# A change to a kernel

A Trainium2 kernel in Tile. Each change is traced through the code before it is run; then its result is given, and at the end why.

## The inputs

From the reference program:

~~~python
D_MODEL = 1024
BATCH = 1
SEQ = 256
DEPTH = 1
D_FF = 2816
A_HEADS = 8
A_HEAD_DIM = 64
A_WIDTH = A_HEADS * A_HEAD_DIM
MOBA_BLOCK = 256
MOBA_TOPK = 3
Q_CHUNK = 64
G_GROUPS = 8
G_CHUNK = 128
G_WIDTH = 512
G_GROUP_DIM = G_WIDTH // G_GROUPS
IN_WIDTH = 3 * A_WIDTH + 2 * G_WIDTH
N_BRANCHES = 2
EPS = 1e-6
kernel_name = "hybrid_moba_gmlp_macaron_block"
_drawn_inputs = setup_inputs
def setup_inputs(seed: int = 0) -> dict:
    key = jax.random.key(seed)
    ks = jax.random.split(key, 24)
    L, D = DEPTH, D_MODEL
    def w(k, shape, fan_in, mult=1.0):
        return jax.random.normal(k, shape, jnp.float32) * (mult * fan_in ** -0.5)
    def gain(k, shape):
        return 1.0 + 0.05 * jax.random.normal(k, shape, jnp.float32)
    def bias(k, shape, s=0.02):
        return s * jax.random.normal(k, shape, jnp.float32)
    return {
        "x": jax.random.normal(ks[0], (BATCH, SEQ, D), jnp.float32),
        "ffn1_norm": gain(ks[1], (L, D)),
        "ffn1_w_gate": w(ks[2], (L, D, D_FF), D),
        "ffn1_w_up": w(ks[3], (L, D, D_FF), D),
        "ffn1_w_down": w(ks[4], (L, D_FF, D), D_FF),
        "mix_norm": gain(ks[5], (L, D)),
        "w_in": w(ks[6], (L, D, IN_WIDTH), D),
        "gmlp_ln_g": gain(ks[7], (L, G_WIDTH)),
        "gmlp_ln_b": bias(ks[8], (L, G_WIDTH)),
        "gmlp_w_s": w(ks[9], (L, G_GROUPS, G_CHUNK, G_CHUNK), G_CHUNK, 0.5),
        "gmlp_b_s": 1.0 + bias(ks[10], (L, G_GROUPS, G_CHUNK), 0.05),
        "w_branch_attn": w(ks[11], (L, A_WIDTH, D), A_WIDTH),
        "w_branch_gmlp": w(ks[12], (L, G_WIDTH, D), G_WIDTH),
        "w_gate": w(ks[13], (L, D, N_BRANCHES * D), D),
        "b_gate": bias(ks[14], (L, N_BRANCHES * D)),
        "w_out": w(ks[15], (L, D, D), D),
        "ffn2_norm": gain(ks[16], (L, D)),
        "ffn2_w_gate": w(ks[17], (L, D, D_FF), D),
        "ffn2_w_up": w(ks[18], (L, D, D_FF), D),
        "ffn2_w_down": w(ks[19], (L, D_FF, D), D_FF),
        "final_norm": gain(ks[20], (D,)),
    }
def setup_inputs(seed=0):
    import zlib
    import numpy as np
    out = dict(_drawn_inputs(seed))
    spreads = {}
    factors = {'gmlp_ln_g': 8.0,
     'gmlp_ln_b': 34.678,
     'gmlp_b_s': 3.592,
     'b_gate': 8.0,
     'ffn2_norm': 3.061}
    for name, (base, spread) in spreads.items():
        noise = np.random.default_rng([zlib.crc32(name.encode()), seed]).standard_normal(out[name].shape)
        drawn = base * np.exp(spread * noise) if base else spread * noise
        out[name] = __import__('jax').numpy.asarray(drawn.astype(out[name].dtype))
    for name, factor in factors.items():
        out[name] = (out[name] * factor).astype(out[name].dtype)
    return out
~~~

## The kernel

This version passes the check below.

~~~python
from contextlib import ExitStack
import numpy as np
import concourse.bass as bass
import concourse.tile as tile
from concourse import mybir
from concourse._compat import with_exitstack
from concourse.masks import make_identity
F32 = mybir.dt.float32
F32R = mybir.dt.float32r
BF16 = mybir.dt.bfloat16
AF = mybir.ActivationFunctionType
ALU = mybir.AluOpType
AX = mybir.AxisListType
PSUM = bass.MemoryType.PSUM
P = 128
D = 1024
S = 256
NT = S // P
DFF = 2816
KB = D // P
FB = DFF // P
HEADS = 8
HD = 64
AW = HEADS * HD
GG = 8
GW = 512
EPS = 1e-6
UC = 256
CH = 256
NC = DFF // CH
FIRST = 2
RING = 5
RAW = 7
DEEP = RING - 1
ALONE = RING - 2
PAIRED = RING - 3
SEVEN = (0, 2, 4, 6)
REST = [k for k in range(FB) if k // 2 not in SEVEN]
PLAIN = len(REST) // 2
WARM = 17
@with_exitstack
def block_kernel(ctx, tc, t, out):
    nc = tc.nc
    consts = ctx.enter_context(tc.tile_pool(name="consts", bufs=1))
    rawp = ctx.enter_context(tc.tile_pool(name="rawp", bufs=RAW))
    sump = ctx.enter_context(tc.tile_pool(name="sump", bufs=2))
    wp = ctx.enter_context(tc.tile_pool(name="wp", bufs=RING))
    act = ctx.enter_context(tc.tile_pool(name="act", bufs=1))
    tmp = ctx.enter_context(tc.tile_pool(name="tmp", bufs=2))
    small = ctx.enter_context(tc.tile_pool(name="small", bufs=4))
    psum = ctx.enter_context(tc.tile_pool(name="psum", bufs=8, space=PSUM))
    dram = ctx.enter_context(tc.tile_pool(name="dram", bufs=1, space=bass.MemoryType.DRAM))
    def bank(name):
        return psum.tile([P, 512], F32, tag="ps", name=name)
    def by_32(x):
        return x.rearrange("p (q t) -> p q t", t=32)
    def h_block(c):
        return h[:, c // 4, :, c % 4 * 32:(c % 4 + 1) * 32]
    ROW = S + 2 * CH
    front = act.tile([P, 2 * FB * S], F32, tag="aT", name="front")
    def load_front(queue, k, end, c0=0, c1=ROW):
        a, b = KB * (k + c0 > 0) + k * ROW + c0, KB + (end - 1) * ROW + c1
        queue.dma_start(front[:, a:b], t["first"][:, a:b])
    load_front(nc.sync, 0, 1, 0, S + CH)
    load_front(nc.scalar, 0, 1, S + CH, ROW)
    load_front(nc.sync, 1, 2)
    ident = consts.tile([P, P], F32, name="ident")
    make_identity(nc, ident)
    nhalf = consts.tile([P, 1], F32, name="nhalf")
    nc.vector.memset(nhalf, -0.5)
    eps = consts.tile([P, 1], F32, name="eps")
    nc.vector.memset(eps, EPS)
    ones = consts.tile([P, P], F32R, name="ones")
    nc.scalar.activation(ones, ident, AF.Identity, scale=0.0, bias=1.0)
    warm = small.tile([P, 1], F32, tag="warm", name="warm", bufs=1)
    nc.scalar.activation(warm, nhalf, AF.Silu)
    zeros = act.tile([P, S], BF16, tag="ws", name="zeros")
    nc.vector.memset(zeros, 0.0)
    wps = bank("warm")
    for i in range(WARM):
        nc.tensor.matmul(wps[:, :S], zeros[:, :P], zeros, start=True, stop=True)
    units = []
    def add_units(name, n):
        first = len(units)
        units.extend((name, i) for i in range(n))
        return first
    f1 = add_units("f1", 2 * NC)
    f1d = []
    for n in range(PLAIN):
        if n < len(SEVEN):
            f1d.append((len(units), n))
            units.extend([("f1s", n, "single"), ("f1s", n, "sums")])
        f1d.append((len(units), None))
        units.append(("f1d", n))
    mq, mk, mgv = (len(units) + i for i in range(3))
    units.extend((name, i) for i in range(2) for name in ("q", "k", "gv"))
    mu, mv = (add_units(name, 2) for name in ("u", "v"))
    mg = add_units("gate", 8)
    mb = len(units)
    units.extend([("bg", 0), ("ba", 0), ("bg", 1), ("ba", 1)])
    mo = add_units("out", 4)
    f2 = add_units("f2", 2 * NC)
    f2d = []
    for i in range(FB // 2):
        f2d.append(len(units))
        units.extend([("f2d", i, "single"), ("f2d", i, "sums")] if i in SEVEN else [("f2d", i)])
    def kind(i):
        return units[i][2] if len(units[i]) > 2 else None
    parts, raws = {}, {}
    fetched, done_to = [2 * FIRST], [2 * FIRST]
    hold = [None]
    def unit_tile(i):
        a, b = t[units[i][0]].shape[2:]
        shape = {"single": [P, 3, 2, 512], "sums": [P, 4, 2, 512]}.get(kind(i), [P, a, 2, b])
        parts[i] = wp.tile(shape, F32R, tag="w", name=f"w{i}")
    def half(i, hf):
        a = t[units[i][0]].shape[2]
        return slice(hf * a // 2, (hf + 1) * a // 2)
    def fetch_to(n):
        while fetched[0] < min(n, hold[0] or n, 2 * len(units)):
            i, hf = divmod(fetched[0], 2)
            fetched[0] += 1
            if kind(i) == "sums":
                continue
            name, u = units[i][:2]
            _, p, a, b = t[name].shape
            raws[i, hf] = rawp.tile([P, a // 2, b], F32, tag="raw", name=f"raw{i}_{hf}")
            nc.sync.dma_start(raws[i, hf], t[name][u][:, half(i, hf), :])
    def split_half(later=False):
        i, hf = divmod(done_to[0], 2)
        if hf == 0:
            unit_tile(i)
        fetch_to(done_to[0] + RAW)
        done_to[0] += 1
        if kind(i):
            return quarters(i, hf)
        w, sl = parts[i], half(i, hf)
        return split(w[:, sl, 0, :], w[:, sl, 1, :], raws.pop((i, hf)), later)
    def quarters(i, hf):
        w = parts[i]
        if kind(i) == "single":
            r = raws[i, hf].rearrange("p one (n c) -> p (one n) c", c=512)
            r, to = (r, w[:, 1:3]) if hf else (r[:, :1], w[:, :1])
        else:
            if hf == 0:
                (a, b), (c, d) = ([r[:, 0, n:n + 512] for n in (0, 512)] for r in [raws.pop((i - 1, k)) for k in range(2)])
                for k in range(2):
                    raws[i, k] = sump.tile([P, 2, 512], F32, tag="sum", name=f"sum{i}_{k}")
                first, second = raws[i, 0], raws[i, 1]
                nc.vector.tensor_add(first[:, 0], a, b)
                nc.vector.tensor_add(first[:, 1], b, d)
                nc.vector.tensor_add(second[:, 0], first[:, 0], d)
                nc.vector.tensor_add(second[:, 1], second[:, 0], c)
            r, to = raws.pop((i, hf)), w[:, 2 * hf:2 * hf + 2]
        return split(to[:, :, 0, :], to[:, :, 1, :], r)
    def split_to(n):
        while done_to[0] < 2 * min(n, len(units)):
            split_half()
        fetch_to(done_to[0] + RAW)
    def unit(i, ahead=PAIRED):
        split_to(i + 1 + ahead)
        return parts[i]
    def mm_high(ps, st, both, first, last):
        nc.tensor.matmul(ps, st, both.rearrange("p two n -> p (two n)"), start=first, stop=last)
    def mm_low(ps, st, both):
        n = both.shape[-1]
        nc.tensor.matmul(ps[:, n:], st, both[:, 0, :], start=False, stop=False)
    def by_passes(sides, ks=range(KB), K=KB):
        for k in ks:
            if k < K - 1:
                for ps, of in sides:
                    (sh, _), both = of(k)
                    mm_high(ps, sh, both, k == 0, False)
        for k in ks:
            for ps, of in sides:
                (_, sl), both = of(k)
                mm_low(ps, sl, both)
        if K - 1 in ks:
            for ps, of in sides:
                (sh, _), both = of(K - 1)
                mm_high(ps, sh, both, False, True)
    def mm3(ps, st, mv_, first, last):
        (sh, sl), (mh, ml) = st, mv_
        nc.tensor.matmul(ps, sh, mh, start=first, stop=False)
        nc.tensor.matmul(ps, sh, ml, start=False, stop=False)
        nc.tensor.matmul(ps, sl, mh, start=False, stop=last)
    def split(hi, lo, src, later=False):
        nc.scalar.copy(hi, src)
        def rest():
            nc.vector.tensor_sub(lo, src, hi.bitcast(F32))
        return rest if later else rest()
    def alloc_T(name, tags):
        return [act.tile([P, 4, 2, S], F32R, tag=tag, name=f"{name}{c}") for c, tag in enumerate(tags)]
    def both_of(nT, k):
        return nT[k // 4][:, k % 4]
    def block_of(nT, k):
        return both_of(nT, k)[:, 0, :], both_of(nT, k)[:, 1, :]
    def in_order():
        return tc.manual_schedule(engines={mybir.EngineType.DVE, mybir.EngineType.Activation})
    squares = {}
    def square(two, pair, name, tag=None):
        if pair == 0:
            squares[name] = act.tile([P, KB, S], F32, tag=tag, name=f"sq{name}")
        to = squares[name][:, 2 * pair:2 * pair + 2, :]
        if len(two.shape) == 4:
            to = to.rearrange("p b (q t) -> p b q t", t=32)
        nc.scalar.activation(to, two, AF.Square, scale=D ** -0.5)
    def token_sums(name, engine=nc.vector):
        sq = squares[name]
        for n in (4, 2, 1):
            engine.tensor_add(sq[:, :n, :], sq[:, :n, :], sq[:, n:2 * n, :])
    def sum_parts(name):
        sq = squares[name]
        squares[name] = tmp.tile([P, 2, S], F32R, tag="hg", name=f"sqp{name}")
        split(squares[name][:, 0, :], squares[name][:, 1, :], sq[:, 0, :])
    def token_factors(name):
        ps = bank(f"sums{name}")
        nc.tensor.matmul(ps, ones, squares.pop(name).rearrange("p two n -> p (two n)"), start=True, stop=True)
        ms = small.tile([P, NT], F32, tag="ms", name=f"ms{name}")
        for j in range(NT):
            so_far = EPS
            for q in range(2):
                own = tmp.tile([P, P], BF16, tag="own", name=f"own{name}{j}{q}", bufs=1)
                to = ms[:, j:j + 1] if q else small.tile([P, 1], F32, tag="ms1", name=f"ms1{name}{j}")
                nc.vector.tensor_tensor_reduce(own, ps[:, q * S + j * P:q * S + (j + 1) * P], ident, 1.0, so_far,
                                               op0=ALU.mult, op1=ALU.add, accum_out=to)
                so_far = to
        r = small.tile([P, NT], F32, tag="rstd", name=f"rstd{name}")
        nc.gpsimd.tensor_tensor(r, ms, nhalf.to_broadcast([P, NT]), op=ALU.pow)
        return [r[:, j:j + 1] for j in range(NT)]
    HALVES = ((0, 512), (512, 512))
    def high_part(nT, c, gain):
        nc.scalar.activation(by_32(block_of(nT, c)[0]), h_block(c), AF.Identity, scale=gain[:, c:c + 1])
    def low_part(nT, c, gain):
        hi, low = block_of(nT, c)
        nc.vector.scalar_tensor_tensor(by_32(low), h_block(c), gain[:, c:c + 1], by_32(hi).bitcast(F32),
                                       op0=ALU.mult, op1=ALU.subtract)
    def down_features(i0, n_units, both_of_k, scale, gain, nT, name, free, near, behind):
        acc = [bank(f"acc{name}{c}") for c in range(KB)]
        K = 2 * n_units
        def blocks(cs, ks):
            def of(c):
                def at(k):
                    w, sl = parts[i0 + k // 2], slice(c * P, (c + 1) * P)
                    return (w[:, k % 2, 0, sl], w[:, k % 2, 1, sl]), both_of_k(k)
                return at
            by_passes([(acc[c], of(c)) for c in cs], ks, K)
        far = n_units - near
        for i in range(far):
            unit(i0 + i, ALONE if i == far - 1 else PAIRED)
            for cs in ((range(4), range(4, 6), range(6, KB)) if i == 0 else (range(KB),)):
                blocks(cs, (2 * i, 2 * i + 1))
            for then in behind[i:i + 1]:
                then()
        lows = []
        for c in range(KB):
            blocks([c], range(2 * far, K))
            for q in range(2):
                nc.vector.scalar_tensor_tensor(h_block(c), by_32(acc[c][:, q * S:(q + 1) * S]), scale, h_block(c),
                                               op0=ALU.mult, op1=ALU.add)
            high_part(nT, c, gain)
            if c:
                low_part(nT, c - 1, gain)
            if c in (4, KB - 1):
                lows.append(split_half(True))
            if c % 2:
                pair = h[:, c // 4, :, (c - 1) % 4 * 32:(c % 4 + 1) * 32]
                square(pair.rearrange("p q (b t) -> p b q t", t=32), c // 2, name, free)
        low_part(nT, KB - 1, gain)
        for rest in lows:
            rest()
        token_sums(name)
        sum_parts(name)
    def product(banks, name, key, st, w, last):
        first = key not in banks
        if first:
            banks[key] = bank(f"acc{name}" + "_".join(map(str, key)))
        mm3(banks[key], st, w, first, last)
    def seven(name, at, i, tokens_of, acc, shared, ahead=DEEP):
        a, b, d = tokens_of(2 * i, 0), tokens_of(2 * i + 1, 0), tokens_of(2 * i + 1, 1)
        last = i == SEVEN[-1]
        def of(w, n):
            return w[:, n, 0, :], w[:, n, 1, :]
        def form(n):
            return tuple(hidden.forms[i][:, n, two, :] for two in range(2))
        w = unit(at, ahead)
        product(shared, name, (1,), a, of(w, 0), last)
        product(acc, name, (0, 0), b, of(w, 1), False)
        product(acc, name, (0, 512), form(3), of(w, 2), False)
        w = unit(at + 1, ahead)
        product(shared, name, (5,), form(0), of(w, 0), last)
        product(shared, name, (7,), form(1), of(w, 1), last)
        product(shared, name, (6,), form(2), of(w, 2), last)
        product(acc, name, (1, 0), d, of(w, 3), False)
    def settle_seven(name, shared, scale, hh):
        p1, p5, p6, p7 = (shared[n,] for n in (1, 5, 6, 7))
        both = sump.tile([P, 2, 512], F32, tag="sum", name=f"both{name}")
        m, u = both[:, 0], both[:, 1]
        def add(x, by, j, c0):
            to = hh[:, j, c0:c0 + 512]
            nc.vector.scalar_tensor_tensor(to, x, by, to, op0=ALU.mult, op1=ALU.add)
        nc.scalar.copy(u, p1)
        add(p1, scale, 0, 0)
        nc.vector.tensor_add(u, p6, u)
        nc.vector.tensor_add(m, p7, u)
        add(m, scale, 1, 0)
        def rest():
            nc.vector.tensor_add(u, p5, u)
            add(u, -scale, 0, 512)
            nc.vector.tensor_add(m, p5, m)
            add(m, -scale, 1, 512)
        return rest
    def down(at, part_of, scale, hh, name, done, cuts, behind):
        acc, shared = {}, {}
        K = 2 * len(at)
        near = K - 4
        def add(ps, j, c0, n):
            sl = slice(c0, c0 + n)
            nc.vector.scalar_tensor_tensor(hh[:, j, sl], ps, scale, hh[:, j, sl], op0=ALU.mult, op1=ALU.add)
        def tokens_of(k, j):
            return tuple(p[:, j * P:(j + 1) * P] for p in part_of(k))
        def ends(j, c0, k):
            return k == (K - 1 if (c0, 512) in cuts[j] else near - 1)
        for i in range(len(at) - 2):
            if i in SEVEN:
                seven(name, at[i], i, tokens_of, acc, shared)
                if i == SEVEN[-1]:
                    settle_seven(name, shared, scale, hh)()
            else:
                w = unit(at[i], DEEP)
                for kk in range(2):
                    for j in range(NT):
                        for c0, n in HALVES:
                            product(acc, name, (j, c0), tokens_of(2 * i + kk, j),
                                    tuple(w[:, kk, two, c0:c0 + n] for two in range(2)), ends(j, c0, 2 * i + kk))
            for then in behind[i:i + 1]:
                then()
        for j in range(NT):
            for c0, n in HALVES:
                if (c0, n) not in cuts[j]:
                    add(acc[j, c0], j, c0, n)
        for j in range(NT):
            for hf, (c0, n) in enumerate(cuts[j]):
                whole = (c0, n) in HALVES
                ps = acc[j, c0] if whole else bank(f"end{name}{j}{c0}")[:, :n]
                for i in range(len(at) - 2, len(at)):
                    for kk in range(2):
                        k = 2 * i + kk
                        w = unit(at[i])
                        mm3(ps, tokens_of(k, j), tuple(w[:, kk, two, c0:c0 + n] for two in range(2)),
                            not whole and k == near, k == K - 1)
                add(ps, j, c0, n)
                done(hh, j, hf)
    def chunk(i0, nT, name, c, us=range(2), ps=None, apart=1, ahead=ALONE):
        if ps is None:
            ps = [bank(f"{name}_{c}{j}") for j in range(NT)]
        for u in us:
            w = unit(i0 + 2 * c + apart * u, ahead)
            for k in range(4):
                for j in range(NT):
                    st = tuple(p[:, j * P:(j + 1) * P] for p in block_of(nT, 4 * u + k))
                    mm3(ps[j], st, (w[:, k, 0, :], w[:, k, 1, :]), u + k == 0, u == 1 and k == 3)
        return ps
    def from_way(to, way):
        squares32 = way.rearrange("(q r) a n -> r q a n", r=32)
        for a in range(4):
            nc.sync.dma_start(to[32 * a:32 * a + 32], squares32[:, :, a, :])
    def by_token(way):
        return way.rearrange("(j p) a n -> p j (a n)", p=P)
    def settle_in(to, back):
        to = to.rearrange("p k two (q c) -> p two q k c", c=32)
        split(to[:, 0], to[:, 1], back.rearrange("p q (k c) -> p q k c", c=32))
    class Hidden:
        def __init__(self, name):
            self.name = name
            self.aT = act.tile([P, FB, 2, S], F32R, tag="aT", name=f"{name}h")
            self.turned, self.way, self.back, self.forms = {}, {}, {}, {}
        def glu(self, c, ps, rs):
            self.turned[c] = tmp.tile([P, NT, CH], F32, tag="hg", name=f"{self.name}t{c}")
            for j in range(NT):
                sg = tmp.tile([P, CH], F32, tag="s", name=f"{self.name}s{c}{j}")
                nc.scalar.activation(sg, ps[j][:, :CH], AF.Silu, scale=rs[j])
                a = tmp.tile([P, CH], F32, tag="a", name=f"{self.name}a{c}{j}")
                nc.vector.scalar_tensor_tensor(a, ps[j][:, CH:], rs[j], sg, op0=ALU.mult, op1=ALU.mult)
                nc.vector.transpose(self.turned[c][:, j, :], a)
        def blocks(self, p):
            return min(4, FB - 4 * p)
        def leave(self, c):
            p, e = divmod(c, 2)
            n = 32 * self.blocks(p)
            if e == 0:
                self.way[p] = dram.tile([S, 4, n], F32, name=f"{self.name}way{p}")
            nc.sync.dma_start(by_token(self.way[p])[:, :, CH * e:CH * (e + 1)], self.turned.pop(c))
        def arrive(self, p):
            n = 32 * self.blocks(p)
            beside = dict(tag="back", bufs=1) if n == P else dict(tag="hg")
            self.back[p] = tmp.tile([P, S // 32, n], F32, name=f"{self.name}back{p}", **beside)
            from_way(self.back[p], self.way.pop(p))
        def form_behind(self, c, tags):
            p, odd = divmod(c - 4, 2)
            for i in SEVEN if p >= 0 and not odd else ():
                if i // 2 == p:
                    n = SEVEN.index(i)
                    if n % 2 == 0:
                        self.two = act.tile([P, 2, 4, 2, P], F32R, tag=tags[n // 2], name=f"{self.name}forms{n}")
                    self.form(p, i % 2, self.two[:, n % 2])
        def form(self, p, e, to):
            def of(j, k):
                return self.back[p][:, 4 * j:4 * j + 4, 64 * e + 32 * k:64 * e + 32 * (k + 1)]
            f = tmp.tile([P, 4, P], F32, tag="form", name=f"{self.name}form{p}{e}", bufs=1)
            of_f = [f[:, n].rearrange("p (q c) -> p q c", c=32) for n in range(4)]
            nc.vector.tensor_sub(of_f[0], of(1, 1), of(1, 0))
            nc.vector.tensor_sub(of_f[1], of(0, 0), of(1, 0))
            nc.vector.scalar_tensor_tensor(of_f[2], of_f[0], -1.0, of(0, 0), op0=ALU.mult, op1=ALU.subtract)
            nc.vector.tensor_add(of_f[3], of_f[2], of(0, 1))
            split(to[:, :, 0, :], to[:, :, 1, :], f)
            self.forms[2 * p + e] = to
        def settle(self, p):
            settle_in(self.aT[:, 4 * p:4 * p + self.blocks(p)], self.back.pop(p))
        def move(self, c):
            if c:
                self.leave(c - 1)
            if c > 2:
                (self.arrive if c % 2 else self.settle)((c - 3) // 2)
        def rest(self):
            last = NC // 2
            def first():
                self.leave(NC - 1)
                self.arrive(last - 1)
                self.arrive(last)
            return [first, lambda: self.settle(last - 1), lambda: self.settle(last)]
    nT = alloc_T("n1", ("nA", "nB"))
    def inputs_of(rows):
        return rows.rearrange("p (k c) -> p k c", k=KB)[:, :, :S]
    for i in range(FIRST):
        unit_tile(i)
    for k in range(KB):
        if k > 1:
            load_front(nc.sync, k, k + 1)
        row = front[:, KB + k * ROW:KB + (k + 1) * ROW]
        x, w, g = row[:, :S], row[:, S:], front[:, k:k + 1]
        x_hi, x_lo = block_of(nT, k)
        hi, lo = (parts[k // 4][:, k % 4, q, :] for q in range(2))
        def x_high():
            nc.scalar.activation(x_hi, x, AF.Identity, scale=g)
        def x_low():
            nc.vector.scalar_tensor_tensor(x_lo, x, g, x_hi.bitcast(F32), op0=ALU.mult, op1=ALU.subtract)
        with in_order():
            x_high()
            if k == 0:
                nc.vector.tensor_copy(hi[:, :CH], w[:, :CH])
                nc.scalar.copy(hi[:, CH:], w[:, CH:])
            else:
                nc.scalar.copy(hi, w)
            x_low()
            for c in (slice(0, CH), slice(CH, 2 * CH)) if k == 0 else (slice(0, 2 * CH),):
                nc.vector.tensor_sub(lo[:, c], w[:, c], hi[:, c].bitcast(F32))
    fetch_to(2 * FIRST + 6)
    sums = [[bank(f"f1_0{j}") for j in range(NT)]]
    for k in range(KB):
        hi, lo = (parts[k // 4][:, k % 4, q, :] for q in range(2))
        st = [tuple(p[:, j * P:(j + 1) * P] for p in block_of(nT, k)) for j in range(NT)]
        for c in (slice(0, CH), slice(CH, 2 * CH)) if k == 0 else (slice(0, 2 * CH),):
            for j in range(NT):
                nc.tensor.matmul(sums[0][j][:, c], st[j][0], hi[:, c], start=k + c.start == 0, stop=False)
        for j in range(NT):
            nc.tensor.matmul(sums[0][j], st[j][1], hi, start=False, stop=False)
        for j in range(NT):
            nc.tensor.matmul(sums[0][j], st[j][0], lo, start=False, stop=k == KB - 1)
    with in_order():
        x = inputs_of(front[:, KB:KB + KB * ROW])
        split_to(f1 + 3)
        for pair in range(KB // 2):
            square(x[:, 2 * pair:2 * pair + 2, :], pair, "1", "nC")
        split_half()
        token_sums("1")
        split_half()
        sum_parts("1")
        sums.append(chunk(f1, nT, "f1", 1))
        rs = token_factors("1")
        sums.append(chunk(f1, nT, "f1", 2))
        hidden = Hidden("f1")
        for c in range(2):
            hidden.glu(c, sums[c], rs)
    ht1 = act.tile([P, NT, D], F32, tag="nD", name="ht1")
    for j in range(NT):
        nc.sync.dma_start(ht1[:, j, :], t["by_tokens"][j * P:(j + 1) * P, :])
    for c in range(2, NC):
        if c > 2:
            sums.append(chunk(f1, nT, "f1", c, ahead=DEEP))
            hidden.form_behind(c, ("h", "nC"))
            for moved in (1, 2, 3) if c == 3 else (c,):
                hidden.move(moved)
        hidden.glu(c, sums[c], rs)
    cols = consts.tile([P, 2 * KB + GG], F32, name="cols")
    nc.sync.dma_start(cols, t["cols"])
    gain2, gain3, bs = cols[:, :KB], cols[:, KB:2 * KB], cols[:, 2 * KB:]
    wsT = act.tile([P, GG, P], F32, tag="ws", name="wsT")
    nc.sync.dma_start(wsT, t["w_sT"])
    nc.gpsimd.affine_select(out=wsT, in_=wsT, compare_op=ALU.is_ge, fill=0.0, base=0,
                            pattern=[[0, GG], [1, P]], channel_multiplier=-1)
    mask = consts.tile([P, P], F32, name="mask")
    nc.gpsimd.memset(mask, 0.0)
    nc.gpsimd.affine_select(out=mask, in_=mask, compare_op=ALU.is_ge, fill=-3.0e38,
                            base=0, pattern=[[-1, P]], channel_multiplier=1)
    nT2 = alloc_T("n2", ("nA", "nB"))
    h = act.tile([P, 2, S // 32, P], F32, tag="h", name="h")
    with in_order():
        h_way = [dram.tile([S, 4, P], F32, name=f"hway{f}") for f in range(2)]
        means = {}
        def add(f, j, ps):
            x = ht1[:, j, f * 512:(f + 1) * 512]
            nc.vector.scalar_tensor_tensor(x, ps, 0.5, x, op0=ALU.mult, op1=ALU.add)
            turned_h = tmp.tile([P, NT, CH], F32, tag="hg", name=f"turnedh{f}{j}").rearrange("p a n -> p (a n)")
            nc.vector.transpose(turned_h, x)
            nc.sync.dma_start(by_token(h_way[f])[:, j], turned_h)
            ss = small.tile([P, 1], F32, tag="ss", name=f"ss2{f}{j}")
            sq = tmp.tile([P, 512], BF16, tag="sq", name=f"sq2{f}{j}", bufs=1)
            nc.scalar.activation(sq, x, AF.Square, scale=D ** -0.5, accum_out=ss)
            m = small.tile([P, 1], F32, tag="ms", name=f"ms2{f}{j}")
            nc.gpsimd.tensor_add(m, ss, means[j] if f else eps)
            means[j] = m
        def norm_parts(f):
            for c in range(4 * f, 4 * f + 4):
                high_part(nT2, c, gain2)
                low_part(nT2, c, gain2)
        rest = hidden.rest()
        acc, shared, settled = {}, {}, []
        def tokens_of(b, j):
            return tuple(p[:, j * P:(j + 1) * P] for p in (hidden.aT[:, b, 0, :], hidden.aT[:, b, 1, :]))
        for n, (at, s) in enumerate(f1d):
            ahead = 1 if len(SEVEN) * 2 - 2 <= n < len(SEVEN) * 2 else DEEP
            if s is not None:
                seven("down1", at, SEVEN[s], tokens_of, acc, shared, ahead)
                if s == len(SEVEN) - 1:
                    settled.append(settle_seven("down1", shared, 0.5, ht1))
            else:
                w = unit(at, ahead)
                slots = range(4 * units[at][1], 4 * units[at][1] + 4)
                ends = slots[-1] == 2 * len(REST) - 1
                for slot, j in [(x, j) for j in range(NT) for x in slots] if ends else [(x, j) for x in slots for j in range(NT)]:
                    f, b = divmod(slot, len(REST))
                    last = b == len(REST) - 1
                    product(acc, "down1", (j, f * 512), tokens_of(REST[b], j),
                            tuple(w[:, slot % 4, two, :] for two in range(2)), last)
                    if last:
                        add(f, j, acc[j, f * 512])
                        if j == NT - 1:
                            from_way(h[:, f], h_way[f])
                            if f == 0:
                                settled.pop()()
            for then in rest[n:n + 1]:
                then()
            if n == len(f1d) - 3:
                norm_parts(0)
        hold[0] = 2 * mg
        psq = chunk(mq, nT2, "q", 0, [0], apart=3)
        rs2 = []
        for j in range(NT):
            rs2.append(small.tile([P, 1], F32, tag=f"rstd2{j}", name=f"rstd2{j}", bufs=1))
            nc.gpsimd.tensor_tensor(rs2[j], means[j], nhalf, op=ALU.pow)
        psk = chunk(mk, nT2, "k", 0, [0], apart=3)
        norm_parts(1)
        psgv = chunk(mgv, nT2, "gv", 0, [0], apart=3)
        mixed = act.tile([P, 2 * FB, S], F32, tag="aT", name="mixed")
        mix_a, mix_b = mixed[:, :FB], mixed[:, FB:]
        def tokens(blocks):
            return blocks.rearrange("p (j a) t -> p j (a t)", j=NT)
        gates = tokens(mix_a[:, :2 * KB])
        gv, va, ut = tokens(mix_a[:, 16:20]), tokens(mix_b[:, 0:4]), tokens(mix_b[:, 4:8])
        lng, lnb = (mix[:, 20:22].rearrange("p a t -> p (a t)") for mix in (mix_a, mix_b))
        prob = [mix_b[:, 8:12, :].rearrange("p a (b n) -> p (a b) n", b=2), mix_b[:, 12:20, :]]
        gmT, = alloc_T("gm", ("nD",))
        gm_way, gm_turned = dram.tile([S, 4, P], F32, name="gmway"), (lng, lnb)
        on_way = [dram.tile([(j + 1) * P, 4, S], F32, name=f"on_way{j}") for j in range(NT)]
        turned, mix = [], []
        qk_way = [dram.tile([S, 4, P], F32, name=f"qkway{i}") for i in range(2)]
        qk_turned = [tokens(mix_b[:, b:b + 4]) for b in (8, 12)]
        def turn_qk(i, ps):
            by_tokens = tokens(mix_a[:, 8 + 4 * i:12 + 4 * i])
            for j in range(NT):
                nc.scalar.activation(by_tokens[:, j], ps[j], AF.Copy, scale=rs2[j])
                nc.vector.transpose(qk_turned[i][:, j], by_tokens[:, j])
        def scores(j):
            n = (j + 1) * P
            per = 512 // n
            pr2 = prob[j].rearrange("p (a two) n -> p a two n", two=2)
            for a0 in range(0, HEADS // 2, per):
                pair = [bank(f"sc{j}{a0}{two}") for two in range(2)]
                for a in range(per):
                    for two in range(2):
                        r = slice(two * HD, (two + 1) * HD)
                        c = slice((a0 + a) * 32, (a0 + a + 1) * 32)
                        nc.tensor.matmul(pair[two][:, a * n:(a + 1) * n], qT[r, a0 + a, j * P:(j + 1) * P],
                                         kT[r, :n // 32, c], start=True, stop=True)
                for two in range(2):
                    ps = pair[two].rearrange("p (a n) -> p a n", a=per)
                    to = pr2[:, a0:a0 + per, two, :]
                    if j:
                        nc.scalar.copy(to[:, :, :n - P], ps[:, :, :n - P])
                    nc.vector.tensor_add(to[:, :, n - P:], ps[:, :, n - P:],
                                         mask[:, None, :].to_broadcast([P, per, P]))
        def exponents(j):
            mx = small.tile([P, HEADS], F32, tag="mx", name=f"mx{j}")
            nc.vector.tensor_reduce(mx, prob[j], axis=AX.X, op=ALU.max)
            nm = small.tile([P, HEADS], F32, tag="nm", name=f"nm{j}")
            nc.vector.tensor_scalar(nm, mx, -(HD ** -0.5), None, op0=ALU.mult)
            sm = small.tile([P, HEADS], F32, tag="sm", name=f"sm{j}")
            for hd in range(HEADS):
                nc.scalar.activation(prob[j][:, hd, :], prob[j][:, hd, :], AF.Exp, bias=nm[:, hd:hd + 1],
                                     scale=HD ** -0.5, accum_out=sm[:, hd:hd + 1])
            return sm
        def probabilities(j, sm):
            n, pr = (j + 1) * P, prob[j]
            ri = small.tile([P, HEADS], F32, tag="ri", name=f"ri{j}")
            nc.vector.reciprocal(ri, sm)
            nc.vector.tensor_mul(pr, pr, ri[:, :, None].to_broadcast([P, HEADS, n]))
            turned.append(mix_a[:, 2 * KB:2 * KB + 4, :] if j == 0 else
                          act.tile([P, KB, S], F32, tag="nC", name="turned1"))
            nc.vector.transpose(turned[j].rearrange("p b (h c) -> p b h c", c=32),
                                pr.rearrange("p h (b c) -> p b h c", c=32))
        def to_keys(j):
            for b in range(4):
                nc.sync.dma_start(on_way[j][:, b, :].rearrange("(k r) n -> r k n", r=32),
                                  turned[j][32 * b:32 * (b + 1)])
        def by_keys(j):
            for t0 in range(j + 1):
                b0 = 8 + 4 * (j + t0)
                nc.sync.dma_start(mix_b[:, b0:b0 + 4, :], on_way[j][t0 * P:(t0 + 1) * P])
        def spatial():
            mix.extend(bank(f"mix{i}") for i in range(2))
            for g in range(GG):
                nc.tensor.matmul(mix[g // 4][:, g % 4 * P:(g % 4 + 1) * P], wsT[:, g, :],
                                 gv[:, :, g * HD:(g + 1) * HD], start=True, stop=True)
        def gated(j, i):
            c = slice(i * S, (i + 1) * S)
            m = tmp.tile([P, 4, HD], F32, tag="s", name=f"mixb{j}{i}")
            nc.vector.tensor_add(m, mix[i].rearrange("p (g j d) -> p j g d", g=4, j=NT)[:, j],
                                 bs[:, 4 * i:4 * i + 4, None].to_broadcast([P, 4, HD]))
            m2 = tmp.tile([P, S], F32, tag="a", name=f"gm{j}{i}")
            nc.vector.tensor_mul(m2, m.rearrange("p g d -> p (g d)"), ut[:, j, c])
            nc.vector.transpose(gm_turned[j][:, c], m2)
        def gate(g, ps):
            c = slice(g * 512, (g + 1) * 512)
            for j in reversed(range(NT)):
                nc.vector.scalar_tensor_tensor(gates[:, j, c], ps[j], rs2[j], gates[:, 0, c],
                                               op0=ALU.mult, op1=ALU.add)
                nc.scalar.activation(gates[:, j, c], gates[:, j, c], AF.Sigmoid)
        def attend(hp):
            po = bank(f"po{hp}")
            for a in range(2):
                hd = 2 * hp + a
                r, c = slice(a * HD, (a + 1) * HD), slice(hd * 32, (hd + 1) * 32)
                nc.tensor.matmul(po[r, :S], va[:, 0, hd * HD:(hd + 1) * HD], mix_b[:, 8:16, c],
                                 start=True, stop=False)
                nc.tensor.matmul(po[r, P:S], va[:, 1, hd * HD:(hd + 1) * HD], mix_b[:, 16:20, c],
                                 start=False, stop=True)
            split(aoT[:, hp, 0, :], aoT[:, hp, 1, :], po[:, :S])
        def layer_norm(j):
            st = small.tile([P, 6], F32, tag="st", name=f"st{j}")
            nc.vector.bn_stats(st, gv[:, j, :])
            mvr = small.tile([P, 2], F32, tag="mvr", name=f"mvr{j}")
            nc.vector.bn_aggr(mvr, st)
            ve = small.tile([P, 1], F32, tag="ve", name=f"ve{j}")
            nc.vector.tensor_scalar(ve, mvr[:, 1:2], EPS, None, op0=ALU.add)
            r = small.tile([P, 1], F32, tag="lnr", name=f"lnr{j}")
            nc.gpsimd.tensor_tensor(r, ve, nhalf, op=ALU.pow)
            nc.vector.scalar_tensor_tensor(gv[:, j, :], gv[:, j, :], mvr[:, 0:1], lng, op0=ALU.subtract, op1=ALU.mult)
            nc.vector.scalar_tensor_tensor(gv[:, j, :], gv[:, j, :], r, lnb, op0=ALU.mult, op1=ALU.add)
        chunk(mq, nT2, "q", 0, [1], psq, 3)
        turn_qk(0, psq)
        chunk(mk, nT2, "k", 0, [1], psk, 3)
        nc.sync.dma_start(by_token(qk_way[0]), qk_turned[0])
        turn_qk(1, psk)
        nc.sync.dma_start(by_token(qk_way[1]), qk_turned[1])
        q_back = tmp.tile([P, S // 32, P], F32, tag="back", name="qback", bufs=1)
        from_way(q_back, qk_way[0])
        qk = act.tile([P, 2, 4 * S], F32, tag="nC", name="qk")
        kT = qk[:, 1].rearrange("p (q c) -> p q c", q=S // 32)
        from_way(kT, qk_way[1])
        nc.sync.dma_start(lng, t["ln_g"].to_broadcast([P, GW]))
        nc.sync.dma_start(lnb, t["ln_b"].to_broadcast([P, GW]))
        hold[0] = None
        fetch_to(done_to[0] + RAW)
        chunk(mgv, nT2, "gv", 0, [1], psgv, 3)
        for j in range(NT):
            nc.scalar.activation(gv[:, j, :], psgv[j], AF.Gelu_apprx_tanh, scale=rs2[j])
        qT = qk[:, 0].rearrange("p (k t) -> p k t", k=4)
        nc.scalar.copy(qT.rearrange("p k (q c) -> p q k c", c=32), q_back.rearrange("p q (k c) -> p q k c", c=32))
        for j in range(NT):
            layer_norm(j)
        psu = chunk(mu, nT2, "u", 0, [0])
        chunk(mu, nT2, "u", 0, [1], psu)
        for j in range(NT):
            nc.scalar.activation(ut[:, j, :], psu[j], AF.Gelu_apprx_tanh, scale=rs2[j])
        scores(0)
        scores(1)
        spatial()
        psv = chunk(mv, nT2, "v", 0, [0])
        nc.sync.dma_start(gates[:, 0, :], t["b_gate"].to_broadcast([P, 2 * D]))
        sums = [exponents(j) for j in range(NT)]
        for j in range(NT):
            gated(j, 0)
        probabilities(0, sums[0])
        to_keys(0)
        chunk(mv, nT2, "v", 0, [1], psv)
        probabilities(1, sums[1])
        for j in range(NT):
            gated(j, 1)
            nc.scalar.activation(va[:, j, :], psv[j], AF.Copy, scale=rs2[j])
        to_keys(1)
        by_keys(0)
        for j in range(NT):
            nc.sync.dma_start(by_token(gm_way)[:, j], gm_turned[j])
        gate(0, chunk(mg, nT2, "g", 0))
        psg = chunk(mg, nT2, "g", 1, [0])
        by_keys(1)
        gm_back = tmp.tile([P, S // 32, P], F32, tag="back", name="gmback", bufs=1)
        from_way(gm_back, gm_way)
        gate(1, chunk(mg, nT2, "g", 1, [1], psg))
        gate(2, chunk(mg, nT2, "g", 2))
        settle_in(gmT, gm_back)
        gate(3, chunk(mg, nT2, "g", 3))
        m_way = [dram.tile([S, 4, UC // 4], F32, name=f"mway{p}") for p in range(4)]
        m_turned = {}
        m_back = [mix_b[:, b:b + 2].rearrange("p a (q n) -> p (a q) n", n=UC // 4) for b in (8, 10, 12, 14)]
        def branch(ps, w, of, j, c):
            for k in range(4):
                st = tuple(p[:, j * P:(j + 1) * P] for p in block_of([of], k))
                mm3(ps, st, tuple(w[:, k, two, c] for two in range(2)), k == 0, k == 3)
        def settle(p):
            for b in range(2):
                k = 2 * p + b
                settle_in(mT[k // 4][:, k % 4:k % 4 + 1], m_back[p][:, :, b * 32:(b + 1) * 32])
        def merge(hf):
            w = unit(mb + 2 * hf, ALONE)
            for j in range(NT):
                ps = bank(f"pg{hf}{j}")
                branch(ps, w, gmT, j, slice(512))
                m = gates[:, j, D + 512 * hf:D + 512 * (hf + 1)]
                nc.vector.tensor_mul(m, ps, m)
                if hf:
                    settle(j)
            w = unit(mb + 2 * hf + 1, PAIRED if hf else ALONE)
            for p in (2 * hf, 2 * hf + 1):
                m_turned[p] = tmp.tile([P, NT, UC], F32, tag="hg", name=f"mt{p}")
                for j in range(NT):
                    ps = bank(f"pa{p}{j}")[:, :UC]
                    branch(ps, w, aoT, j, slice((p % 2) * UC, (p % 2 + 1) * UC))
                    m = gates[:, j, p * UC:(p + 1) * UC]
                    nc.vector.tensor_mul(m, ps, m)
                    nc.vector.tensor_add(m, m, gates[:, j, D + p * UC:D + (p + 1) * UC])
                    nc.vector.transpose(m_turned[p][:, j], m)
                nc.sync.dma_start(by_token(m_way[p]), m_turned[p])
            for p in (2 * hf, 2 * hf + 1):
                from_way(m_back[p], m_way[p])
        aoT, = alloc_T("ao", ("nC",))
        for hp in range(4):
            attend(hp)
        merge(0)
        mT = alloc_T("mg", ("nA", "nB"))
        merge(1)
        nT3 = alloc_T("n3", ("nC", "nD"))
        down_features(mo, 4, lambda k: both_of(mT, k), 1.0, gain3, nT3, "3", "aT", 1,
                      [lambda: settle(2), lambda: settle(3)])
        hidden = Hidden("f2")
        sums = [chunk(f2, nT3, "f2", 0), chunk(f2, nT3, "f2", 1, [0])]
        rs = token_factors("3")
        chunk(f2, nT3, "f2", 1, [1], sums[1])
        squares32 = act.tile([P, KB, KB, 32], F32, tag="nB", name="squares32")
        for c in range(2):
            hidden.glu(c, sums[c], rs)
            for b in range(4 * c, 4 * c + 4):
                nc.vector.transpose(squares32[:, b].rearrange("p (f c) r -> p f c r", f=2),
                                    h[:, :, b, :].rearrange("p f (c r) -> p f c r", r=32))
    hd = dram.tile([S, D], F32, name="hd")
    ht = act.tile([P, NT, D], F32, tag="nA", name="ht")
    for c in range(2, NC):
        ps = chunk(f2, nT3, "f2", c, ahead=DEEP)
        if c == 2:
            hidden.move(1)
        hidden.form_behind(c, ("h", "nB"))
        hidden.move(c)
        hidden.glu(c, ps, rs)
        if c == 3:
            for a in range(4):
                nc.sync.dma_start(hd[:, a * UC:(a + 1) * UC].rearrange("(b c) n -> c b n", c=32),
                                  squares32[32 * a:32 * a + 32].rearrange("p b k r -> p b (k r)"))
        elif c == 5:
            for j in range(NT):
                nc.sync.dma_start(ht[:, j, :], hd[j * P:(j + 1) * P, :])
        elif c == 7:
            gain4 = act.tile([P, D], F32, tag="ws", name="gain4")
            nc.sync.dma_start(gain4, t["final_norm"].to_broadcast([P, D]))
    last_cuts = (HALVES, ((0, 512), (512, 256), (768, 256)))
    ms, o = {}, {}
    def done3(new, j, i):
        c0, n = last_cuts[j][i]
        sl = slice(c0, c0 + n)
        if i == 0:
            o[j] = act.tile([P, 2 * D], F32, tag=f"n{'CD'[j]}", name=f"o{j}")
        last = c0 + n == D
        ss = small.tile([P, 1], F32, tag="ss", name=f"ss4{j}{i}")
        sq = tmp.tile([P, 512], BF16, tag="sq", name=f"sq4{j}{i}", bufs=1)
        if last:
            nc.vector.tensor_tensor_reduce(sq[:, :n], new[:, j, sl], new[:, j, sl], 1.0 / D, ms[j],
                                           op0=ALU.mult, op1=ALU.add, accum_out=ss)
        else:
            nc.scalar.activation(sq[:, :n], new[:, j, sl], AF.Square, scale=D ** -0.5, accum_out=ss)
        nc.vector.tensor_mul(o[j][:, sl], new[:, j, sl], gain4[:, sl])
        if not last:
            m = small.tile([P, 1], F32, tag="ms", name=f"ms4{j}{i}")
            nc.gpsimd.tensor_add(m, ss, ms[j] if i else eps)
            ms[j] = m
            return
        r = small.tile([P, 1], F32, tag="rstd", name=f"rstd4{j}")
        nc.gpsimd.tensor_tensor(r, ss, nhalf, op=ALU.pow)
        y, rows = o[j][:, :D], slice(j * P, (j + 1) * P)
        if j == 0:
            nc.scalar.activation(y[:, :512], y[:, :512], AF.Copy, scale=r)
            nc.gpsimd.tensor_mul(y[:, 512:], y[:, 512:], r.to_broadcast([P, 512]))
            nc.sync.dma_start(out[rows, :512], y[:, :512])
            nc.sync.dma_start(out[rows, 512:], y[:, 512:])
        else:
            nc.scalar.activation(y[:, :384], y[:, :384], AF.Copy, scale=r)
            nc.scalar.dma_start(out[rows, :384], y[:, :384])
            for a, b in ((384, 704), (704, D)):
                nc.vector.tensor_scalar(y[:, a:b], y[:, a:b], r, None, op0=ALU.mult)
                nc.sync.dma_start(out[rows, a:b], y[:, a:b])
    down(f2d, lambda k: (hidden.aT[:, k, 0, :], hidden.aT[:, k, 1, :]), 0.5, ht, "h3", done3, last_cuts,
         hidden.rest())
def _packed(inputs):
    def cols(w, k, c):
        kk, n = w.shape
        return w.reshape(kk // P, P, n // c, c).transpose(2, 1, 0, 3)
    def by_half(w):
        return w.reshape(2, KB // 2, P, -1).transpose(0, 2, 1, 3)
    def rows(w):
        kk, n = w.shape
        return w.reshape(kk // (2 * P), 2, P, n).transpose(0, 2, 1, 3)
    def columns(g, n):
        return g.reshape(n, P).T
    a = {k: np.asarray(v) for k, v in inputs.items()}
    order = np.arange(D).reshape(4, KB, P // 4).transpose(1, 0, 2).reshape(-1)
    x = a["x"][0][:, order]
    w_in = a["w_in"][0][order]
    pairs = {n: np.stack([a[f"ffn{n}_w_{of}"][0][order].reshape(D, NC, CH) for of in ("gate", "up")], 2)
             for n in (1, 2)}
    by_k = np.concatenate([x.reshape(S, KB, P).transpose(2, 1, 0),
                           pairs[1][:, 0].reshape(KB, P, 2 * CH).transpose(1, 0, 2)], 2)
    hidden = np.concatenate([p * 512 + np.arange(32 * 4 * n).reshape(4, n, 32).transpose(1, 0, 2).reshape(-1)
                             for p in range(-(-FB // 4)) for n in [min(4, FB - 4 * p)]])
    four = np.arange(512).reshape(4, 4, P // 4).transpose(1, 0, 2).reshape(-1)
    merged = np.concatenate([p * UC + np.arange(UC).reshape(4, 2, P // 4).transpose(1, 0, 2).reshape(-1)
                             for p in range(4)])
    def chunks(w):
        return w.reshape(2, 4, P, -1, 512).transpose(3, 0, 2, 1, 4).reshape(-1, P, 4, 512)
    turned = np.arange(D).reshape(4, 2, 4, P // 4).transpose(1, 0, 2, 3).reshape(-1)
    down1 = a["ffn1_w_down"][0][hidden][:, turned]
    first = np.concatenate([columns(a["ffn1_norm"][0][order], KB), by_k.reshape(P, -1)], 1)
    got = {
        "first": first,
        "f1": chunks(pairs[1]), "f2": chunks(pairs[2]),
        "by_tokens": a["x"][0][:, turned],
        "f1s": rows(down1)[list(SEVEN)],
        "f1d": down1.reshape(FB, P, 2, 512)[REST].transpose(2, 0, 1, 3).reshape(PLAIN, 4, P, 512).transpose(0, 2, 1, 3),
        "f2d": rows(a["ffn2_w_down"][0][hidden]),
        "q": by_half(w_in[:, :AW][:, four]), "k": by_half(w_in[:, AW:2 * AW][:, four]),
        "v": by_half(w_in[:, 2 * AW:3 * AW]),
        "u": by_half(w_in[:, 3 * AW:3 * AW + GW]), "gv": by_half(w_in[:, 3 * AW + GW:]),
        "gate": chunks(a["w_gate"][0][order]),
        "ba": cols(a["w_branch_attn"][0], AW, 512), "bg": cols(a["w_branch_gmlp"][0][four], GW, 512),
        "out": rows(a["w_out"][0][merged][:, order]),
        "cols": np.concatenate([columns(a["mix_norm"][0][order], KB), columns(a["ffn2_norm"][0][order], KB),
                                a["gmlp_b_s"][0].T], 1),
        "b_gate": a["b_gate"],
        "final_norm": a["final_norm"][None],
        "ln_g": a["gmlp_ln_g"], "ln_b": a["gmlp_ln_b"],
        "w_sT": a["gmlp_w_s"][0].transpose(2, 0, 1),
    }
    return {k: np.ascontiguousarray(v) for k, v in got.items()}
def kernel(**inputs):
    import concourse.bacc as bacc
    from concourse.bass_utils import run_bass_kernel_spmd
    nc = bacc.Bacc("TRN2", target_bir_lowering=False, num_devices=1, dynamic_dma_scratch_size=1024)
    arrays, t = {}, {}
    for name, a in _packed(inputs).items():
        arrays[f"in_{name}"] = a
        t[name] = nc.dram_tensor(f"in_{name}", a.shape, mybir.dt.from_np(a.dtype), kind="ExternalInput").ap()
    out = nc.dram_tensor("out_dram", (S, D), F32, kind="ExternalOutput").ap()
    with tile.TileContext(nc) as tc:
        with tc.manual_schedule(engines={mybir.EngineType.PE, mybir.EngineType.SP}):
            block_kernel(tc, t, out)
    r = run_bass_kernel_spmd(nc, [arrays], core_ids=[0])
    return r.results[0]["out_dram"].reshape(1, S, D)
~~~

## The check

Each version is built for the chip and then run in the instruction-level simulator with its race detector on. The run must end, and the outputs must be finite and agree with the reference within bounds. A version can fail by a data race, a semaphore race, a deadlock, NaN or inf, wrong values, a read of memory that it has not written, or a refusal by the build. The simulator fills memory that was never written with NaN and refuses most reads of bytes that still belong to an earlier tile. Tile gives a tile its slot at its first write; tiles of one tag take their slots in the order in which the code first writes them, while other ready work may be reordered; a deadlock over slots is found when the kernel is built.

## Change 1, to the kernel above

~~~diff
--- before.py
+++ after.py
@@ -184,6 +184,26 @@
         nc.tensor.matmul(ps, sh, mh, start=first, stop=False)
         nc.tensor.matmul(ps, sh, ml, start=False, stop=False)
         nc.tensor.matmul(ps, sl, mh, start=False, stop=last)
+    wrote = {}
+    def half_product(key, ps, st, mv_, lower, first, last):
+        rows = slice(P // 2, P) if lower else slice(P // 2)
+        (sh, sl), (mh, ml) = st, mv_
+        for i, (s, m) in enumerate(((sh, mh), (sh, ml), (sl, mh))):
+            ins = nc.tensor.matmul(ps, s[rows], m[rows], start=first and i == 0, stop=last and i == 2)
+            was = wrote.get(key)
+            if i == 0 and was and was[0] != lower:
+                tc.add_manual_dep(ins.ins, was[1].ins.name,
+                                  mybir.DependencyInfo(mybir.DependencyClass.Sync, mybir.DependencyReason.DATA),
+                                  reason="one half at a time")
+            yield
+        wrote[key] = lower, ins
+    def quad(jobs):
+        a, b, c, d = jobs
+        for step, (x, y) in enumerate(((a, b), (c, d), (b, a), (d, c))):
+            late = step > 1
+            for _ in zip(half_product(*x[:4], False, x[4] and not late, x[5] and late),
+                         half_product(*y[:4], True, y[4] and not late, y[5] and late)):
+                pass
     def split(hi, lo, src, later=False):
         nc.scalar.copy(hi, src)
         def rest():
@@ -311,7 +331,7 @@
             add(m, -scale, 1, 512)
         return rest
     def down(at, part_of, scale, hh, name, done, cuts, behind):
-        acc, shared = {}, {}
+        acc, shared = {(j, c0): bank(f"acc{name}{j}{c0}") for j in range(NT) for c0, _ in HALVES}, {}
         K = 2 * len(at)
         near = K - 4
         def add(ps, j, c0, n):
@@ -329,10 +349,9 @@
             else:
                 w = unit(at[i], DEEP)
                 for kk in range(2):
-                    for j in range(NT):
-                        for c0, n in HALVES:
-                            product(acc, name, (j, c0), tokens_of(2 * i + kk, j),
-                                    tuple(w[:, kk, two, c0:c0 + n] for two in range(2)), ends(j, c0, 2 * i + kk))
+                    k = 2 * i + kk
+                    quad([((name, j, c0), acc[j, c0], tokens_of(k, j), tuple(w[:, kk, two, c0:c0 + 512] for two in range(2)),
+                           False, ends(j, c0, k)) for j, c0 in ((0, 0), (1, 512), (0, 512), (1, 0))])
             for then in behind[i:i + 1]:
                 then()
         for j in range(NT):
~~~

### Trace

1. The diff, hunk by hunk.
 - Hunk 1 adds `wrote`, `half_product` and `quad`. A 128-row product becomes two 64-row products (partitions 0-63 and 64-127) into one PSUM region, with manual dependencies between halves.
 - Hunk 2 fills `acc` in `down` with four banks of tag "ps" before the loop, under keys (0,0), (0,512), (1,0), (1,512).
 - Hunk 3 replaces the `product` calls of the non-seven units with `quad`, with `first` as the literal `False`.
 - No new tag, semaphore or SBUF tile appears. Only the last `down` (ffn2) is touched; `f1d` keeps its own `acc, shared, settled = {}, {}, []`.

2. Banks. The ffn2 phase needs four `acc` banks and four `shared` banks, keys (1,), (5,), (6,), (7,), so eight in all. The pool has `bufs=8`. A tile takes its slot at its first write rather than at `bank(...)`, so early creation occupies nothing by itself. First writes at i=0 come in the order of `seven`: (1,), (0,0), (0,512), (5,), (7,), (6,), (1,0). At i=1 `quad` writes (1,512). The creation order of the acc names is (0,0), (0,512), (1,0), (1,512) and the writes keep it. After `settle_seven`, the shared banks are read out. At the end, `bank(f"end{name}{j}{c0}")` for (512,256) and (768,256) can take those freed banks. No shortage of space shows here.

3. Operand legality. `s[rows]` is `[64, 128]`, `m[rows]` is `[64, 512]`, and both start at partition 0 or both at 64. Row tiles at 0 and 64 are allowed here, and the output is 512 fp32 columns, one bank. `w` is `[P, a, 2, b]` with b = 1024, so `w[:, kk, two, c0:c0+512]` is in bounds for c0 = 512. `tokens_of(k, j)` gives 128 columns of `hidden.aT`. Both are F32R as before. Nothing illegal is found in shape or partition.

4. Who starts each accumulation group? `product` says:
 - `first = key not in banks`
 - `if first: banks[key] = bank(...)`
 - `mm3(banks[key], st, w, first, last)`, which passes `start=first`.

 At i=0 (0 is in `SEVEN`), `product(acc, name, (0, 0), b, of(w, 1), False)` finds (0,0) already in `acc`, since hunk 2 put it there. So `first` is False and the matmul goes out with `start=False`. The same holds for (0,512) with `form(3)` and for (1,0) with `d`. The shared keys still start with True, because `shared` is `{}`.

5. Could `quad` start the remaining bank, (1,512)? Its tuple ends `False, ends(j, c0, k)`. In `quad`, `x[4] and not late` is then False, and `half_product` has `start=first and i == 0`, also False. At i=1, k=2, the first write of (1,512) has `start=False`. The middle trips (i=3, k=6, 7) and the last loop trips (i=18, 19) are likewise False.

6. Could the near phase start them? For a whole cut it calls `mm3(ps, ..., not whole and k == near, k == K - 1)`, where `not whole` is False. With K = 44 and near = 40, only the two "end" banks start there. So none of the four acc banks ever receives a starting matmul, and no memset of `acc` is printed.

7. What do these matmuls add to? All eight banks were cycled earlier by ffn2: `sums = [chunk(f2, ...)...]` and `ps = chunk(f2, nT3, "f2", c, ahead=DEEP)` write gate and up products over 512 columns and 128 partitions per bank. The Trainium skill's page on PSUM states that a matmul without `first_mm` adds where the has-written bit is set, that VectorE and ScalarE reads leave the bits alone, and that nothing resets them between tiles. So the bits of those banks are set, and the first acc matmul adds onto a gate/up sum that belongs to an earlier tile. It therefore reads another tile's bytes. Were that let through, `add(ps, ...)` would mix 0.5 times a stale finite sum into `hh`, which makes the output wrong.

8. The dependencies between halves. Does `wrote[key] = lower, ins` run for both generators? Each generator yields three times inside its loop and stores after the loop. `quad` runs `zip(half_product(x, False), half_product(y, True))`. On the fourth round, zip advances the first generator, which stores and stops. zip then ends without advancing the second, so the lower half's store is never executed. `wrote` therefore only ever holds `lower=False` entries.

9. Consequences in the first `quad`, with a=(0,0), b=(1,512), c=(0,512), d=(1,0).
 - Step 1: a upper, b lower. Recorded: a.
 - Step 2: c upper, d lower. Recorded: c.
 - Step 3: b upper looks up b, finds nothing, and gets no dependency on b lower. a lower finds `(False, ins)` and gets one.
 - Step 4: d upper gets none; c lower gets one.

 In the next quad (kk=1), a upper finds `was[0] == False`, equal to `lower`, so it gets no dependency on the preceding a lower. c upper has the same gap. b lower and d lower do get theirs.

10. Does queue order close that? The TensorE page says matmuls start and complete in program order. However, the PSUM page says different row tiles may not access one bank at the same time, that software must keep them apart, and that a breach can raise the collision error or give wrong sums. Partitions 0-63 and 64-127 are different row tiles, and `b` lower and `b` upper go to one bank with six other half matmuls between them. Whether those six keep the pair apart rests on timing and not on a wait. This is a second fault, a possible PSUM bank conflict.

11. The dependency that is made: `tc.add_manual_dep(ins.ins, was[1].ins.name, ...)`. The named instruction was issued earlier on the same engine. If the new one waits for it, no cycle forms.

12. Last flags. `ends(1, 512, 39)` is true (near-1 = 39), and it is applied only to the late halves. The other keys end at k = 43 in the near phase. This agrees with the old code.

13. Weighing. The missing start is certain on every schedule and is met first in program order: `product(acc, name, (0, 0), ...)` at i=0, before any `quad`. It accumulates onto bytes of an earlier f2 tile whose bits are set, so a refusal of that stale read is the foremost expectation. The lost `wrote` entries (bank conflict between row tiles from i=1) come next. Plain wrong values would follow if neither is reported.

Verdict before the run: it reads memory that it has not written, or goes out of bounds (chance of passing: 3 in 100).

### Result

The version read memory that it had not written, or went out of bounds.

~~~text
RuntimeError: Attempt to read data for psum tensor acch300_3995 (id: 106) accessed memory that's potentially conflicting with
  - f2_71_3647 (line 54, id: 99)
~~~

## Trying a fix

Steps 4 to 6 found it: `acch300_3995` is key (0, 0), prefilled, so its first matmul lacks a start while its bank still carries `f2_71_3647`. Each group needs one starting write, (1, 512) inside `quad`. Step 8's lost lower entries in `wrote` are mended too.

~~~diff
--- before.py
+++ after.py
@@ -196,6 +196,6 @@
                                   mybir.DependencyInfo(mybir.DependencyClass.Sync, mybir.DependencyReason.DATA),
                                   reason="one half at a time")
+            wrote[key] = lower, ins
             yield
-        wrote[key] = lower, ins
     def quad(jobs):
         a, b, c, d = jobs
@@ -332,5 +332,5 @@
         return rest
     def down(at, part_of, scale, hh, name, done, cuts, behind):
-        acc, shared = {(j, c0): bank(f"acc{name}{j}{c0}") for j in range(NT) for c0, _ in HALVES}, {}
+        acc, shared = {}, {}
         K = 2 * len(at)
         near = K - 4
@@ -351,6 +351,12 @@
                 for kk in range(2):
                     k = 2 * i + kk
-                    quad([((name, j, c0), acc[j, c0], tokens_of(k, j), tuple(w[:, kk, two, c0:c0 + 512] for two in range(2)),
-                           False, ends(j, c0, k)) for j, c0 in ((0, 0), (1, 512), (0, 512), (1, 0))])
+                    jobs = []
+                    for j, c0 in ((0, 0), (1, 512), (0, 512), (1, 0)):
+                        first = (j, c0) not in acc
+                        if first:
+                            acc[j, c0] = bank(f"acc{name}{j}{c0}")
+                        jobs.append(((name, j, c0), acc[j, c0], tokens_of(k, j),
+                                     tuple(w[:, kk, two, c0:c0 + 512] for two in range(2)), first, ends(j, c0, k)))
+                    quad(jobs)
             for then in behind[i:i + 1]:
                 then()
~~~

With `acc` empty, `seven` starts (0, 0), (0, 512) and (1, 0), and the lower half of (1, 512) starts its bank at k = 2; its upper half then adds. The count stays at eight banks. Storing before each `yield` keeps the last matmul of both halves, so every change of half gets its dependency, always on an earlier instruction. The remaining risk is how the simulator with its race detector takes same-engine waits and 64-row F32R tiles, which the first fault hid. Chance of passing: 82 in 100.

The patched version failed with a data race.

~~~text
PsumBankConflict: PSUM bank conflict (core 0): PE WRITE(acch31512_4064) and the earlier PE WRITE(acch31512_4064) both use PSUM bank 2, partitions 0-31, and nothing orders them: the earlier instruction is PE instruction #2117 and engine PE is only synchronized with PE instructions through #2090. PSUM collision: two Tensor Engine matmuls from different row tiles (stationary operands at SBUF partitions 64 and 0, tiling mode 64x128) write the same PSUM bank quadrant (partitions 0-127 and 0-127) without ordering. The PE array runs different row tiles of one tiling mode concurrently; on trn2 this is NRT error 1004 (PSUM_COLLISION) at 4 or more fp32 columns per matmul and silently wrong sums at 1-2 columns. Order the two with a semaphore wait, or put them on different banks. (neuron-cc's scheduler fences such pairs, in a pass concourse does not run; Tile serializes the accesses to each PSUM bank.)
[cut]
~~~

### A second try, on top of the first

The stale read is gone, so the missing start was a real fault. Behind it, two row tiles collide in bank 2 of `acch31512`, key (1, 512), with nothing ordering them. Its half at partition 64 goes out in `quad`'s first step and its half at 0 in the third. The first patch records both halves, so an edge is requested, yet PE is synchronized only through #2090 while the earlier write is #2117. Twenty-seven back reaches past one quad's 24 matmuls, so the edge from PE to PE likely produced no wait and left queue order only. A repair that keeps both halves on one bank has to supply an actual wait or an explicit drain. A Pool write to `warm`, never read and already allocated, can wait for the first half and be awaited by the second, at no new space.

~~~diff
--- before.py
+++ after.py
@@ -186,14 +186,20 @@
         nc.tensor.matmul(ps, sl, mh, start=False, stop=last)
     wrote = {}
+    def after(later, earlier):
+        tc.add_manual_dep(later.ins, earlier.ins.name,
+                          mybir.DependencyInfo(mybir.DependencyClass.Sync, mybir.DependencyReason.DATA),
+                          reason="one half at a time")
     def half_product(key, ps, st, mv_, lower, first, last):
         rows = slice(P // 2, P) if lower else slice(P // 2)
         (sh, sl), (mh, ml) = st, mv_
         for i, (s, m) in enumerate(((sh, mh), (sh, ml), (sl, mh))):
+            was = wrote.get(key)
+            turn = i == 0 and was is not None and was[0] != lower
+            if turn:
+                beat = nc.gpsimd.memset(warm, 0.0)
+                after(beat, was[1])
             ins = nc.tensor.matmul(ps, s[rows], m[rows], start=first and i == 0, stop=last and i == 2)
-            was = wrote.get(key)
-            if i == 0 and was and was[0] != lower:
-                tc.add_manual_dep(ins.ins, was[1].ins.name,
-                                  mybir.DependencyInfo(mybir.DependencyClass.Sync, mybir.DependencyReason.DATA),
-                                  reason="one half at a time")
+            if turn:
+                after(ins, beat)
             wrote[key] = lower, ins
             yield
~~~

Each change of half now passes through Pool: the memset waits for the last matmul of one half, and the first matmul of the other waits for the memset. Both edges cross engines and point backwards in program order, so they should become waits without a cycle. About 250 small Pool writes are added and no tile. The risks are that `memset` returns no handle for the edge, or that another row tile pair, a full product beside a half one, shows next. Chance of passing: 66 in 100.

The patched version passed the check.

The run confirms that the order through Pool closes the collision; the patched version was not run on a chip. It cures the fault: a wait stands only where a bank changes half, and halves that go to different banks still go out in pairs. The two last runs differ only in the Pool writes and edges, which replace the edge from PE to PE; the store before `yield` was not tested alone. The full products of `seven` beside half ones got no wait, and the check accepted them. "About 250 small Pool writes" is false: 10 quads give 4 + 9 * 8 = 76.

## Why change 1 failed

Two rules decide it, both from the Trainium skill's PSUM page. A matmul without `start` adds where the has-written bit is set, so a group on columns whose bits are set needs one starting write, or a bank zeroed before it. Two row tiles of one tiling mode may not write one bank and quadrant at once, and software has to order them.

Before the change, `acc, shared = {}, {}` let `product` start every bank of `acc` and `shared`, and each product used all 128 rows, so no bank was written by two row tiles.

The first run bears out the missing start as a fault of its own. The run after the first patch shows that the lost `wrote` entries were only part of the second one: with both halves recorded, the edge from PE to PE still gave no order that the check accepts. The edge through Pool did.

The result would be wrong on a chip too. The f2 matmuls set those bits, and nothing on the chip guards the rule, so finite stale sums would be added without an error.

The trace in hindsight. The forecast was right. Steps 4 and 7 decided it.

False steps:
- Step 5, "last loop trips (i=18, 19)": FB = 2816/128 = 22 and `f2d` has 11 units, so the loop ends at i=7, 8 with k=14 to 17.
- Step 6, "K = 44 and near = 40": K = 22, near = 18.
- Step 12, "near-1 = 39" and "k = 43": the values are 17 and 21.

The conclusions there survive the recount.

The bank conflict of steps 8 to 10 was real, as the run after the first patch shows. It went deeper than those steps say: where they count a dependency as made, it was only requested, from PE to PE. The patched version stores both halves and puts a Pool write between them.

To carry over. When PSUM banks are put into a dictionary ahead of a loop, check whether a helper infers the start flag from the key's absence, and find for each bank the matmul that still starts it, or the zero fill that stands in for it. When two row tiles share a bank, check that a requested dependency becomes a wait: an edge from TensorE to TensorE may leave only queue order.
